# A change to a kernel

A Trainium2 kernel in raw Bass. Each change is traced through the code before it is run; then its result is given, and at the end why.

## The inputs

From the reference program:

~~~python
D_MODEL = 1024
BATCH = 1
SEQ = 256
DEPTH = 1
CHUNK = 64
EPS = 1e-6
GLA_HEADS = 4
GLA_DK = 64
GLA_DV = 128
GLA_GATE_RANK = 16
GLA_GATE_TAU = 16.0
GLA_GATE_BIAS_INIT = 2.0
ATT_HEADS = 8
ATT_DH = 64
N_BACK_CHUNKS = 8
BAND_CHUNKS = N_BACK_CHUNKS + 1
REL_CLIP = 256
MASK_VALUE = -1e30
N_EXPERTS = 32
TOP_K = 4
D_FF = D_MODEL
SWIGLU_ALPHA = 1.702
SWIGLU_LIMIT = 7.0
MOE_BLOCK = 256
GLA_QK_W = GLA_HEADS * GLA_DK
GLA_V_W = GLA_HEADS * GLA_DV
ATT_W = ATT_HEADS * ATT_DH
MIX_W = GLA_V_W + ATT_W
IN_SIZES = (GLA_QK_W, GLA_QK_W, GLA_V_W, GLA_GATE_RANK, GLA_V_W, ATT_W, ATT_W, ATT_W)
IN_W = sum(IN_SIZES)
IN_SPLITS = [int(s) for s in np.cumsum(IN_SIZES)[:-1]]
kernel_name = "hybrid_gla_bandattn_moe_block"
_drawn_inputs = setup_inputs
def setup_inputs(seed: int = 0) -> dict:
    key = jax.random.key(seed)
    ks = jax.random.split(key, 17)
    f32 = jnp.float32
    L, D = DEPTH, D_MODEL
    nrm = lambda k, shape, s: jax.random.normal(k, shape, f32) * s
    return {
        "x": nrm(ks[0], (BATCH, SEQ, D), 1.0),
        "norm1_g": 1.0 + nrm(ks[1], (L, D), 0.02),
        "w_in": nrm(ks[2], (L, D, IN_W), D ** -0.5),
        "gla_gate_up": nrm(ks[3], (L, GLA_GATE_RANK, GLA_QK_W), GLA_GATE_RANK ** -0.5),
        "gla_gate_bias": GLA_GATE_BIAS_INIT + nrm(ks[4], (L, GLA_QK_W), 0.1),
        "gla_norm_g": 1.0 + nrm(ks[5], (L, GLA_DV), 0.02),
        "q_norm_g": 1.0 + nrm(ks[6], (L, ATT_DH), 0.02),
        "k_norm_g": 1.0 + nrm(ks[7], (L, ATT_DH), 0.02),
        "rel_bias": nrm(ks[8], (L, ATT_HEADS, 2 * REL_CLIP + 1), 0.3),
        "w_out": nrm(ks[9], (L, MIX_W, D), MIX_W ** -0.5),
        "norm2_g": 1.0 + nrm(ks[10], (L, D), 0.02),
        "router_w": nrm(ks[11], (L, D, N_EXPERTS), D ** -0.5),
        "router_b": nrm(ks[12], (L, N_EXPERTS), 0.01),
        "moe_w_in": nrm(ks[13], (L, N_EXPERTS, D, 2 * D_FF), D ** -0.5),
        "moe_b_in": nrm(ks[14], (L, N_EXPERTS, 2 * D_FF), 0.01),
        "moe_w_out": nrm(ks[15], (L, N_EXPERTS, D_FF, D), D_FF ** -0.5),
        "moe_b_out": nrm(ks[16], (L, N_EXPERTS, D), 0.01),
    }
def setup_inputs(seed=0):
    import zlib
    import numpy as np
    out = dict(_drawn_inputs(seed))
    spreads = {}
    factors = {'q_norm_g': 3.012,
     'k_norm_g': 8.0,
     'moe_b_in': 8.0,
     'moe_b_out': 8.0,
     'gla_norm_g': 2.912,
     'router_b': 2.815}
    for name, (base, spread) in spreads.items():
        noise = np.random.default_rng([zlib.crc32(name.encode()), seed]).standard_normal(out[name].shape)
        drawn = base * np.exp(spread * noise) if base else spread * noise
        out[name] = __import__('jax').numpy.asarray(drawn.astype(out[name].dtype))
    for name, factor in factors.items():
        out[name] = (out[name] * factor).astype(out[name].dtype)
    return out
~~~

## The kernel

This version passes the check below. Parts that the changes do not touch are left out, as marked.

~~~python
from contextlib import ExitStack
import concourse.bass as bass
from concourse import mybir
P = 128
D = 1024
S = 256
T = S // P
CHUNK = 64
NCH = S // CHUNK
KD = D // P
EPS = 1e-6
GH, GDK, GDV, GRANK, GTAU = 4, 64, 128, 16, 16.0
AH, ADH = 8, 64
REL_CLIP = 256
MASK_VALUE = -1e30
NE, TOPK, F = 32, 4, 1024
ALPHA, LIMIT = 1.702, 7.0
GROUP = 512
UNITS = 4
SPLITS = 3
AQ, AK, AV, GQK, GV, OG = range(6)
GROUP_COL = (1552, 2064, 2576, 0, 512, 1040)
LR_COL = 1024
SLOTS = 64
ROUNDS = S // SLOTS
PAIRS = 2
EPI = 2 * PAIRS
ITERS = NE // EPI
CHUNK_F = 2048
RING = 16
JOB_CHUNKS = 2 * KD + KD
ITER_CHUNKS = PAIRS * JOB_CHUNKS
EXTRA = 4
FIRST_EXTRA = RING - EXTRA
F32 = mybir.dt.float32
F32R = mybir.dt.float32r
# ... lines 37 to 39 left out
ALU = mybir.AluOpType
ACT = mybir.ActivationFunctionType
AX = mybir.AxisListType.X
def build(nc, x, norm1_g, w_in, gla_gate_up, gla_gate_bias, gla_norm_g, q_norm_g, k_norm_g,
          rel_bias, w_out, norm2_g, router_w, router_b, moe_w_in, moe_b_in, moe_w_out,
          moe_b_out, out):
    with ExitStack() as ctx:
        def sb(name, shape, dt=F32):
            return ctx.enter_context(nc.sbuf_tensor(name, shape, dt))
        def sem(name):
            return ctx.enter_context(nc.semaphore(name))
        with nc.sbuf_tensor("split_parts", [P, 5 * CHUNK_F], F32R) as split_parts:
            parts = split_parts[:, :]
        ring = sb("ring", [P, RING, CHUNK_F])
        acc = sb("acc", [P, T, D])
        area = sb("area", [P, 15104])
        bias_parts = sb("bias_parts", [P, 3 * D], BF16)
        ident = sb("ident", [P, P])
        later = sb("later", [P, P])
        before = sb("before", [P, P])
# ... lines 60 to 63 left out
        expert_iota = sb("expert_iota", [P, NE])
        expert_diff = sb("expert_diff", [P, P])
        pair_first = sb("pair_first", [P, NE // 2])
        gains = sb("gains", [P, 19])
        w_router = sb("w_router", [P, KD, NE])
        b_router = sb("b_router", [P, NE])
        stat = sb("stat", [P, 128])
        gates = sb("gates", [P, T, NE])
# ... lines 72 to 79 left out
        def part(base, off, *dims):
            n = 1
            for d in dims:
                n *= d
            v = base[:, off:off + n]
            if len(dims) == 1:
                return v
            names = "abc"[:len(dims)]
            return v.rearrange("p (%s) -> p %s" % (" ".join(names), " ".join(names)),
                               **{c: d for c, d in zip(names, dims)})
        def split_part(off, *dims):
            return part(parts, off, *dims)
# ... lines 92 to 108 left out
        w_lr = part(area, o + 6400, KD, GRANK)
        gate_up = area[0:GRANK + 1, o + 6528:o + 6784]
        params = part(area, o + 6784, P)
        spare = ring[:, :, :].rearrange("p s f -> p (s f)")
        A0 = 6 * CHUNK_F
        scores = [part(spare, A0, AH, P), part(spare, A0 + 1024, AH, S)]
        probT = [part(spare, A0 + 3072, AH, S), part(spare, A0 + 5120, AH, P)]
        rel = [part(spare, A0 + 6144, AH, P), part(spare, A0 + 7168, AH, S)]
        att_qT = part(spare, A0 + 9216, AH // 2, S)
        att_kT = part(spare, A0 + 10240, AH // 2, S)
        square = part(spare, A0 + 11264, 2 * GROUP)
        b_in_raw = part(spare, 5 * CHUNK_F, 2 * D)
        b_out_raw = part(area, o + 4096, D)
        bias_rest = part(area, o + 5120, D)
        w_buf = [part(spare, (12 + 2 * (g % 2)) * CHUNK_F, KD, GROUP) for g in range(6)]
        w_out_sb = part(spare, 12 * CHUNK_F, KD, D)
        extra = [part(area, at, CHUNK_F) for at in (2048, 0, 11264, 9216)]
        glu_c = part(area, 0, 2, GROUP)
        sig = part(area, 1024, 2, GROUP)
        lin_c = part(area, 2048, 2, GROUP)
        act_t = part(area, 3072, 2, GROUP)
        h2_parts = [part(area, 4096 + 1024 * i, 1024).bitcast(BF16).rearrange("p (t d) -> p t d", t=T)
                    for i in range(3)]
# ... lines 132 to 138 left out
        pick = [part(area, 13632 + 128 * i, 128).bitcast(BF16).rearrange("p (t s) -> p t s", t=T)
                for i in range(PAIRS)]
# ... lines 141 to 145 left out
        bank = [ctx.enter_context(nc.psum_tensor(f"bank{i}", [P, 512], F32)) for i in range(8)]
        g1_in, g1_turned, g1_ready = map(sem, ("g1_in", "g1_turned", "g1_ready"))
        x_in0, params_in, small_in, rel_in, bias_in = map(sem, ("x_in0", "params_in", "small_in", "rel_in", "bias_in"))
# ... lines 149 to 156 left out
        pool_step, ident_ready, consts_ready, bias_split = map(sem, ("pool_step", "ident_ready", "consts_ready", "bias_split"))
# ... lines 158 to 160 left out
        params_turned, gains_ready = map(sem, ("params_turned", "gains_ready"))
# ... lines 162 to 178 left out
        att_mixed, mix_psum, x1_ready = map(sem, ("att_mixed", "mix_psum", "x1_ready"))
        sq2, root2, rstd2 = map(sem, ("sq2", "root2", "rstd2"))
        part0_ready, rest_ready, part1_ready, h2_ready = map(
            sem, ("part0_ready", "rest_ready", "part1_ready", "h2_ready"))
# ... lines 183 to 191 left out
        hiddenT_psum, hiddenT_ready, gatherT_psum, gatherT_ready = map(
            sem, ("hiddenT_psum", "hiddenT_ready", "gatherT_psum", "gatherT_ready"))
        y_psum, y_ready, comb_psum, comb_added = map(sem, ("y_psum", "y_ready", "comb_psum", "comb_added"))
        G1, G2, GN, GQ, GK = 0, KD, 2 * KD, 2 * KD + 1, 2 * KD + 2
        block = ctx.enter_context(nc.Block())
        def flag_column(quad, rnd):
            return (rnd - 1) * ITERS + quad
        def all_rounds(eng, run, no_more=None):
# ... lines 200 to 223 left out
        def _(sp):
            for t in range(T):
                sp.dma_start(acc[:, t, :], x[0, t * P:(t + 1) * P, :]).then_inc(x_in[t], 16)
            def load_group(g):
                c = GROUP_COL[g]
                sp.dma_start(w_buf[g], w_in[0, :, c:c + GROUP].rearrange("(k p) n -> p k n", p=P))\
                    .then_inc(w_in_full[g], 16)
            def fill(buf, full, quad, c):
                job, r = divmod(c, JOB_CHUNKS)
                if r < 2 * KD:
                    k, e = divmod(r, 2)
                    src = moe_w_in[0, bass.ds(quad * EPI + 2 * job + e, 1), k * P:(k + 1) * P, :]
                    dst = buf.rearrange("p (a f) -> p a f", a=1)
                    src = src.rearrange("a p f -> p a f")
                else:
                    rows, e = divmod(r - 2 * KD, 2)
                    src = moe_w_out[0, bass.ds(quad * EPI + 2 * job + e, 1), 2 * P * rows:2 * P * (rows + 1), :]
                    src = src.rearrange("a (p b) d -> p a (b d)", b=2)
                    dst = buf.rearrange("p (a f) -> p a f", a=1)
                sp.dma_start(dst, src).then_inc(full, 16)
            def fill_ring(slot, quad, c):
                fill(ring[:, slot, :], ring_full[slot], quad, c)
            def fill_extra(i):
                fill(extra[i], extra_full[i], 0, FIRST_EXTRA + i)
            for i in range(4):
# ... lines 249 to 251 left out
                    .then_inc(w_first_full[i], 16)
            load_group(AK)
            sp.dma_start(params[8:16, :], norm2_g[0].rearrange("(k p) -> k p", p=P)).then_inc(params_in, 16)
            sp.dma_start(params[16:17, :], gla_norm_g).then_inc(params_in, 16)
            for row, g in ((17, q_norm_g), (18, k_norm_g)):
                for b in range(2):
                    sp.dma_start(params[row:row + 1, b * 64:b * 64 + 64], g).then_inc(params_in, 16)
            sp.dma_start(w_lr[:, :, :], w_in[0, :, LR_COL:LR_COL + GRANK].rearrange("(k p) n -> p k n", p=P))\
                .then_inc(small_in, 16)
# ... lines 261 to 270 left out
            for i in range(3):
                rows = slice(32 * i, 32 * i + 32)
                sp.dma_start(b_in_raw[rows, :], moe_b_in[0]).then_inc(bias_in, 16)
                sp.dma_start(b_out_raw[rows, :], moe_b_out[0]).then_inc(bias_in, 16)
            def load_w_out(b):
                sp.dma_start(w_out_sb[:, 4 * b:4 * b + 4, :],
                             w_out[0, b * 512:(b + 1) * 512, :].rearrange("(k p) n -> p k n", p=P))\
                    .then_inc(w_out_full[b], 16)
            for g in (AV, GQK, GV, OG):
                sp.wait_ge(w_low_ready, UNITS * (g - 1))
                load_group(g)
            sp.wait_ge(bias_split, 1)
            fill_ring(5, 0, 5)
            for b in range(2):
                sp.wait_ge(w_low_ready, UNITS * (GV + b + 1))
                load_w_out(b)
            sp.wait_ge(units_used, UNITS * 6)
            for slot in range(5):
                fill_ring(slot, 0, slot)
            sp.wait_ge(gla_summed, 2)
            sp.wait_ge(att_psum, 2)
            for slot in range(6, 12):
                fill_ring(slot, 0, slot)
            fill_extra(0)
            sp.wait_ge(glaT_psum, 2)
            fill_extra(2)
            sp.wait_ge(att_mixed, 1)
            for slot in range(14, RING):
                fill_ring(slot, 0, slot + RING)
            sp.wait_ge(mix_psum, 4)
            fill_extra(1)
            for slot in range(12, 14):
                fill_ring(slot, 0, slot + RING)
            sp.wait_ge(h2_ready, 2)
            fill_extra(3)
            def run(it, quad, rnd):
                first = isinstance(it, int)
                for c in range(RING if first else 0, ITER_CHUNKS):
                    if first and FIRST_EXTRA + RING <= c < 2 * RING:
                        continue
                    sp.wait_ge(chunks_used, it * ITER_CHUNKS + c - RING + 1)
                    fill_ring(c % RING, quad, c)
            def store(n):
                dh, t = divmod(n, 2)
                cols = slice(dh * GROUP, (dh + 1) * GROUP)
                sp.dma_start(out[0, t * P:(t + 1) * P, cols], acc[:, t, cols]).then_inc(out_stored, 16)
            def store_after_round_0():
                for n in range(4):
                    sp.wait_ge(comb_added, 4 * PAIRS * ITERS - 3 + n)
                    store(n)
# ... lines 321 to 329 left out
        def _(pool):
            steps = [0]
            def step(ins):
                steps[0] += 1
                ins.then_inc(pool_step, 1)
                pool.wait_ge(pool_step, steps[0])
# ... lines 336 to 363 left out
            for n in range(3):
# ... lines 365 to 370 left out
                if n < 2:
                    step(ins)
            ins.then_inc(bias_split, 1)
        @block.scalar
        def _(act):
            act.dma_start(params[0:8, :], norm1_g[0].rearrange("(k p) -> k p", p=P)).then_inc(g1_in, 16)
            units = [0]
            def high_parts(count):
                for n in range(units[0], units[0] + count):
                    g, i = divmod(n, UNITS)
                    act.wait_ge(w_in_full[g] if g else w_first_full[i], 16)
                    if n >= SPLITS:
                        act.wait_ge(units_used, n - SPLITS + 1)
                    act.activation(w_high[n % SPLITS], w_buf[g][:, 2 * i:2 * i + 2, :], ACT.Copy)\
                        .then_inc(w_high_ready, 1)
                units[0] += count
            def hT_high_part(n):
                half, t = divmod(n, 2)
                act.wait_ge(hT_written, n + 1)
                act.activation(hT_high[:, 4 * half:4 * half + 4, t * P:(t + 1) * P],
                               hT[:, 4 * half:4 * half + 4, t * P:(t + 1) * P], ACT.Copy)\
                    .then_inc(hT_high_ready, 1)
# ... lines 393 to 409 left out
            def project_out(g):
                act.wait_ge(units_used, UNITS * (g + 1))
                for t in range(T):
                    act.activation(proj[:, t, g * GROUP:(g + 1) * GROUP], bank[4 + 2 * (g % 2) + t][:, :],
                                   ACT.Copy, scale=stat[:, t:t + 1]).then_inc(proj_ready, 1)
            def squares(g):
                act.wait_ge(proj_ready, 2 * g + 2)
                if g:
                    act.wait_ge(qk_summed, 2 * g)
                for t in range(T):
                    act.activation(square[:, t * GROUP:(t + 1) * GROUP], proj[:, t, g * GROUP:(g + 1) * GROUP],
                                   ACT.Square).then_inc(qk_squared, 1)
                act.wait_ge(qk_summed, 2 * g + 2)
                act.activation(stat[:, 32 + 16 * g:48 + 16 * g], stat[:, 64 + 16 * g:80 + 16 * g], ACT.Sqrt,
                               bias=eps[:, 0:1], scale=1.0 / ADH).then_inc(qk_root, 1)
# ... lines 425 to 439 left out
            for n in range(4):
# ... lines 441 to 443 left out
                act.activation(dst[:, 2 * (n % 2):2 * (n % 2) + 2, :],
                               bank[n][:, :].rearrange("p (a b) -> p a b", a=2), ACT.Copy,
                               scale=gains[:, gain:gain + 1]).then_inc(qkT_ready, 1)
            high_parts(4)
            project_out(GQK)
# ... lines 449 to 451 left out
            def exps(t):
                act.wait_ge(max_ready, t + 1)
                for h in range(AH):
                    ins = act.activation(scores[t][:, h, :], scores[t][:, h, :], ACT.Exp,
                                         bias=stat[:, 8 + 8 * t + h:9 + 8 * t + h],
                                         accum_out=stat[:, 96 + 8 * t + h:97 + 8 * t + h])
                ins.then_inc(exp_ready, 1)
# ... lines 459 to 481 left out
            act.wait_ge(proj_ready, 12)
            act.wait_ge(bias_split, 1)
            act.activation(out_gate, proj[:, :, 5 * GROUP:6 * GROUP], ACT.Sigmoid).then_inc(gate_sig, 1)
            for n in range(4):
# ... lines 486 to 500 left out
            for n in range(2):
                act.wait_ge(glaT_psum, n + 1)
                act.activation(mixT[:, 2 * n:2 * n + 2, :], bank[4 + n][:, :].rearrange("p (a b) -> p a b", a=2),
                               ACT.Copy, scale=gains[:, GN:GN + 1]).then_inc(glaT_ready, 1)
            for t in range(T):
                act.wait_ge(x1_ready, (2, 4)[t])
# ... lines 507 to 516 left out
                act.wait_ge(rest_ready, t + 1)
                act.activation(h2_parts[1][:, t, :], h2_rest, ACT.Copy).then_inc(part1_ready, 1)
            for t in range(T):
                act.wait_ge(top_ready, t + 1)
                act.activation(top_exp[:, t, :], top_val[:, t, 0:TOPK], ACT.Exp, bias=stat[:, 4 + t:5 + t])\
                    .then_inc(top_expd, 1)
            def run(it, quad, rnd):
                for a in range(PAIRS):
                    j = it * PAIRS + a
                    for hf in range(2):
                        act.wait_ge(glu_clipped, 2 * j + hf + 1)
                        act.activation(sig[:, hf, :], glu_c[:, hf, :], ACT.Sigmoid, scale=ALPHA)\
                            .then_inc(sig_ready, 1)
                    for hf in range(2):
                        act.wait_ge(hiddenT_psum, 2 * j + hf + 1)
                        act.activation(actT[:, 4 * hf:4 * hf + 4, :],
                                       bank[4 + hf][:, :].rearrange("p (a b) -> p a b", a=4), ACT.Copy)\
                            .then_inc(hiddenT_ready, 1)
                    act.wait_ge(gatherT_psum, j + 1)
                    act.activation(gatherT, bank[0][:, 0:S], ACT.Copy).then_inc(gatherT_ready, 1)
                    for dh in range(2):
                        act.wait_ge(y_psum, 2 * j + dh + 1)
                        act.activation(y_sb[:, dh, :], bank[6 + dh][:, :], ACT.Copy).then_inc(y_ready, 1)
            all_rounds(act, run)
        @block.vector
        def _(dve):
            steps = [0]
            def step(ins):
                steps[0] += 1
                ins.then_inc(vec_step, 1)
                dve.wait_ge(vec_step, steps[0])
            dve.wait_ge(g1_turned, 1)
            dve.tensor_copy(gains[:, 0:KD], bank[6][:, 0:KD]).then_inc(g1_ready, 1)
            dve.wait_ge(g1_ready, 1)
            units = [0]
            def low_parts(count):
                for n in range(units[0], units[0] + count):
                    g, i = divmod(n, UNITS)
                    dve.wait_ge(w_high_ready, n + 1)
                    dve.tensor_tensor(w_low[n % SPLITS], w_buf[g][:, 2 * i:2 * i + 2, :], w_high[n % SPLITS],
                                      ALU.subtract)\
                        .then_inc(w_low_ready, 1)
                units[0] += count
            def hT_quarter(n):
                half, t = divmod(n, 2)
                dve.wait_ge(hT_psum, n + 1)
                g = gains[:, G1 + 4 * half:G1 + 4 * half + 4].unsqueeze(2)
                dve.tensor_tensor(hT[:, 4 * half:4 * half + 4, t * P:(t + 1) * P],
                                  bank[2 * t + half][:, :].rearrange("p (c s) -> p c s", c=4),
                                  g.to_broadcast([P, 4, P]), ALU.mult).then_inc(hT_written, 1)
            def hT_low_part(n):
                half, t = divmod(n, 2)
                dve.wait_ge(hT_high_ready, n + 1)
                at = slice(4 * half, 4 * half + 4), slice(t * P, (t + 1) * P)
                dve.tensor_tensor(hT_low[:, at[0], at[1]], hT[:, at[0], at[1]], hT_high[:, at[0], at[1]],
                                  ALU.subtract).then_inc(hT_low_ready, 1)
# ... lines 573 to 583 left out
            dve.reciprocal(stat[:, 0:2], stat[:, 2:4]).then_inc(rstd1, 1)
            low_parts(2)
            dve.wait_ge(params_turned, 1)
            dve.tensor_copy(gains[:, KD:], bank[7][:, KD:19]).then_inc(gains_ready, 1)
            low_parts(2)
            def normalise(g):
                for t in range(T):
                    dve.wait_ge(qk_squared, 2 * g + t + 1)
                    dve.tensor_reduce(stat[:, 64 + 16 * g + 8 * t:72 + 16 * g + 8 * t],
                                      square[:, t * GROUP:(t + 1) * GROUP].rearrange("p (h d) -> p h d", h=AH),
                                      AX, ALU.add).then_inc(qk_summed, 1)
                dve.wait_ge(qk_root, g + 1)
                r = stat[:, 32 + 16 * g:48 + 16 * g]
                step(dve.reciprocal(r, r))
                for t in range(T):
                    v = proj[:, t, g * GROUP:(g + 1) * GROUP].rearrange("p (h d) -> p h d", h=AH)
                    rs = stat[:, 32 + 16 * g + 8 * t:40 + 16 * g + 8 * t].unsqueeze(2)
                    dve.tensor_tensor(v, v, rs.to_broadcast([P, AH, ADH]), ALU.mult).then_inc(qk_normed, 1)
# ... lines 602 to 605 left out
            dve.wait_ge(small_in, 80)
            dve.wait_ge(gains_ready, 1)
            dve.tensor_tensor(w_router[:, :, :], w_router[:, :, :],
                              gains[:, G2:G2 + KD].unsqueeze(2).to_broadcast([P, KD, NE]), ALU.mult)\
# ... lines 610 to 633 left out
            def scale_probs(t):
                dve.wait_ge(exp_ready, t + 1)
                r = stat[:, 96 + 8 * t:104 + 8 * t]
                step(dve.reciprocal(r, r))
                dve.tensor_tensor(scores[t], scores[t], r.unsqueeze(2).to_broadcast([P, AH, P * (t + 1)]), ALU.mult)\
                    .then_inc(prob_ready, 1)
# ... lines 640 to 679 left out
            for t in range(T):
# ... lines 681 to 685 left out
                ins.then_inc(gla_normed, 1)
            def residual(t, dh):
                dve.wait_ge(mix_psum, 2 * t + dh + 1)
                v = acc[:, t, dh * GROUP:(dh + 1) * GROUP]
                dve.tensor_tensor(v, bank[(6, 7, 0, 1)[2 * t + dh]][:, :], v, ALU.add).then_inc(x1_ready, 1)
            def x1_turned(t):
                dve.wait_ge(x1T_psum, 2 * t + 2)
                dve.tensor_copy(x1T[:, 4:8, t * P:(t + 1) * P], bank[3 + 2 * t][:, :].rearrange("p (a b) -> p a b", a=4))\
                    .then_inc(x1T_dve, 1)
            def rms(t):
                dve.wait_ge(root2, t + 1)
                dve.reciprocal(stat[:, t:t + 1], stat[:, 2 + t:3 + t]).then_inc(rstd2, 1)
            def split_rest(t):
                dve.wait_ge(part0_ready, t + 1)
                dve.scalar_tensor_tensor(h2_rest, acc[:, t, :], stat[:, t:t + 1], h2_parts[0][:, t, :],
                                         ALU.mult, ALU.subtract).then_inc(rest_ready, 1)
            def split_last(t):
                dve.wait_ge(part1_ready, t + 1)
                dve.tensor_tensor(h2_parts[2][:, t, :], h2_rest, h2_parts[1][:, t, :], ALU.subtract)\
                    .then_inc(h2_ready, 1)
            def choose(t):
                dve.wait_ge(logit_psum, t + 1)
# ... lines 708 to 718 left out
                dve.tensor_reduce(mask[:, t, :], onehot[:, TOPK * t:TOPK * (t + 1), :].rearrange("p k e -> p e k"),
                                  AX, ALU.add).then_inc(mask_ready, 1)
            def pick_biases(a, quad):
                dve.tensor_scalar(bias_pick[a], expert_diff[:, :], pair_first[:, bass.ds(quad * PAIRS + a, 1)], None,
                                  ALU.is_equal).then_inc(bias_pick_ready, 1)
# ... lines 724 to 746 left out
            def find_rounds():
                step(dve.tensor_reduce(counts[0:1, 32:40], bank[5][0:1, 0:NE].rearrange("p (q e) -> p q e", e=EPI),
                                       AX, ALU.max))
                for r in range(1, ROUNDS):
                    dve.tensor_scalar(flags[0:1, flag_column(0, r):flag_column(0, r) + ITERS], counts[0:1, 32:40],
                                      float(SLOTS * r), None, ALU.is_gt)
                step(dve.tensor_reduce(counts[0:1, 40:41], counts[0:1, 32:40], AX, ALU.max))
                dve.tensor_scalar(flags[0:1, 24:25], counts[0:1, 40:41], float(SLOTS), None, ALU.is_gt)\
                    .then_inc(flags_ready, 1)
            def spread_gates():
# ... lines 757 to 768 left out
                step(ins)
            def route(j, a, quad, rnd, gated):
                for e in range(2):
                    for t in range(T):
                        n = quad * EPI + 2 * a + e
                        at = slot_of[:, t, rnd, bass.ds(n, 1)]
                        if gated:
                            ins = dve.tensor_scalar(pick_gated[a][:, t, e * SLOTS:(e + 1) * SLOTS], slot_iota[:, :],
                                                    at, gates[:, t, bass.ds(n, 1)], ALU.is_equal, ALU.mult)
                        else:
                            ins = dve.tensor_scalar(pick[a][:, t, e * SLOTS:(e + 1) * SLOTS], slot_iota[:, :],
                                                    at, None, ALU.is_equal)
                ins.then_inc(gated_ready if gated else route_ready, 1)
            def packed(j, a, halves=(0, 1)):
                for n in halves:
                    dve.wait_ge(pack_psum, 2 * j + n + 1)
                    g = gains[:, G2 + 4 * n:G2 + 4 * n + 4].unsqueeze(2)
                    dve.tensor_tensor(xeT[a][:, 4 * n:4 * n + 4, :], bank[6 + n][:, :].rearrange("p (c s) -> p c s", c=4),
                                      g.to_broadcast([P, 4, P]), ALU.mult).then_inc(pack_ready, 1)
            def hidden(j):
                for hf in range(2):
                    dve.wait_ge(hidden_psum, 4 * j + 2 * hf + 1)
                    dve.tensor_scalar(glu_c[:, hf, :], bank[hf][:, :], LIMIT, None, ALU.min).then_inc(glu_clipped, 1)
                    dve.wait_ge(hidden_psum, 4 * j + 2 * hf + 2)
                    dve.tensor_scalar(lin_c[:, hf, :], bank[2 + hf][:, :], LIMIT, -LIMIT, ALU.min, ALU.max)\
                        .then_inc(lin_clipped, 1)
                for hf in range(2):
                    dve.wait_ge(sig_ready, 2 * j + hf + 1)
                    dve.tensor_tensor(sig[:, hf, :], glu_c[:, hf, :], sig[:, hf, :], ALU.mult).then_inc(glu_ready, 1)
                    dve.wait_ge(glu_ready, 2 * j + hf + 1)
                    dve.scalar_tensor_tensor(act_t[:, hf, :], lin_c[:, hf, :], 1.0, sig[:, hf, :], ALU.add, ALU.mult)\
                        .then_inc(hidden_ready, 1)
            def combine(j):
                for n in range(4):
                    dh, t = divmod(n, 2)
                    dve.wait_ge(comb_psum, 3 * j + max(n, 1))
                    v = acc[:, t, dh * GROUP:(dh + 1) * GROUP]
                    dve.tensor_tensor(v, bank[4 + n][:, :], v, ALU.add).then_inc(comb_added, 1)
            def run(it, quad, rnd):
                j = it * PAIRS
                first = isinstance(it, int)
                if not first:
                    dve.wait_ge(comb_psum, 3 * j)
                    pick_biases(0, quad)
                route(j, 0, quad, rnd, False)
                if first:
                    packed(0, 0, (0,))
                    spread_gates()
                    find_rounds()
                pick_biases(1, quad)
                route(j + 1, 1, quad, rnd, False)
                route(j, 0, quad, rnd, True)
                route(j + 1, 1, quad, rnd, True)
                packed(j, 0, (1,) if first else (0, 1))
                hidden(j)
                packed(j + 1, 1)
                combine(j)
                hidden(j + 1)
                combine(j + 1)
# ... lines 828 to 830 left out
        def _(pe):
            pe.wait_ge(ident_ready, 1)
            pe.wait_ge(g1_in, 16)
            pe.transpose(bank[6][:, 0:KD], params[0:KD, :], ident[0:KD, 0:KD]).then_inc(g1_turned, 1)
            for half in range(2):
                for t in range(T):
# ... lines 837 to 841 left out
            def project(g, middle=None):
                if g >= 2:
                    pe.wait_ge(proj_ready, 2 * (g - 1))
                if g == 1:
                    pe.wait_ge(gains_ready, 1)
                for i in range(UNITS):
                    if i == 2 and middle:
                        middle()
                    n = g * UNITS + i
                    pe.wait_ge(w_low_ready, n + 1)
                    high, low = w_high[n % SPLITS], w_low[n % SPLITS]
                    for t in range(T):
                        if g == 0:
                            pe.wait_ge(hT_low_ready, 2 * (i // 2) + t + 1)
                        for kk in range(2):
                            k = 2 * i + kk
                            for h, w in ((hT_high, high), (hT_high, low), (hT_low, high)):
                                ins = pe.matmul(bank[4 + 2 * (g % 2) + t][:, :], h[:, k, t * P:(t + 1) * P], w[:, kk, :],
                                                start=(k == 0 and w is high and h is hT_high),
                                                stop=(k == KD - 1 and h is hT_low))
                    ins.then_inc(units_used, 1)
            project(AQ)
            pe.wait_ge(params_in, 16 * 6)
            pe.transpose(bank[7][:, 0:19], params[0:19, :], ident[0:19, 0:19]).then_inc(params_turned, 1)
            project(AK)
            pe.wait_ge(small_in, 80)
            for t in range(T):
# ... lines 869 to 872 left out
            def turn_low_rank():
                pe.wait_ge(low_rank_ready, 2)
                for t in range(T):
                    ins = pe.transpose(bank[1][0:GRANK, t * P:(t + 1) * P], low_rank[:, t, :], ident[:, :])
                ins.then_inc(lrT_psum, 1)
# ... lines 878 to 966 left out
            for n in range(NCH):
# ... lines 968 to 972 left out
                if c:
                    ins.then_inc(gla_psum, 1)
            def mix(t, first_k, cols=(0, 1)):
                for dh in cols:
                    for k in range(first_k, first_k + 4):
                        ins = pe.matmul(bank[(6, 7, 0, 1)[2 * t + dh]][:, :], mixT[:, k, t * P:(t + 1) * P],
                                        w_out_sb[:, k, dh * GROUP:(dh + 1) * GROUP], start=(k == 4), stop=(k == 3))
                    if first_k == 0:
                        ins.then_inc(mix_psum, 1)
                    elif t == 1 and dh == 1:
                        ins.then_inc(att_mixed, 1)
            def turn_x1(t, half):
                pe.wait_ge(x1_ready, 2 * t + half + 1)
                for k in range(4 * half, 4 * half + 4):
                    ins = pe.transpose(bank[2 + 2 * t + half][:, (k % 4) * P:(k % 4 + 1) * P],
                                       acc[:, t, k * P:(k + 1) * P], ident[:, :])
                ins.then_inc(x1T_psum, 1)
            def logits(t):
                pe.wait_ge(x1T_act, t + 1)
                for k in range(KD):
                    if k == 4:
                        pe.wait_ge(x1T_dve, t + 1)
                    ins = pe.matmul(bank[6 + t][:, 0:NE], x1T[:, k, t * P:(t + 1) * P], w_router[:, k, :],
                                    start=(k == 0), stop=(k == KD - 1))
                ins.then_inc(logit_psum, 1)
# ... lines 998 to 1027 left out
            def pack(j, a, first, halves=(0, 1)):
                pe.wait_ge(route_ready, j + 1)
                if first:
                    pe.wait_ge(h2_ready, 2)
                elif a == 0:
                    pe.wait_ge(comb_added, 4 * j)
                for c in range(4 * halves[0], 4 * halves[-1] + 4):
                    for t in range(T):
                        for i in range(3):
                            ins = pe.matmul(bank[6 + c // 4][:, (c % 4) * P:(c % 4 + 1) * P],
                                            h2_parts[i][:, t, c * P:(c + 1) * P], pick[a][:, t, :],
                                            start=(t == 0 and i == 0), stop=(t == T - 1 and i == 2))
                            if a == 1 and c == 0 and t == 0 and i == 0:
                                ins.then_inc(chunks_used, 1)
                    if c % 4 == 3:
                        ins.then_inc(pack_psum, 1)
            def chunk(c, first):
                return extra[c - FIRST_EXTRA] if first and FIRST_EXTRA <= c < RING else ring[:, c % RING, :]
            def arrived(it, c, first):
                if first and FIRST_EXTRA <= c < RING:
                    pe.wait_ge(extra_full[c - FIRST_EXTRA], 16)
                    return
                fills = c // RING + (1 if c % RING < FIRST_EXTRA else 0)
                pe.wait_ge(ring_full[c % RING], it * (16 * (ITER_CHUNKS // RING)) + 16 * fills)
            def hidden_bias(j, a, first):
                pe.wait_ge(bias_pick_ready, j + 1)
                if first:
                    pe.wait_ge(bias_split, 1)
                    pe.wait_ge(x1_ready, 4)
                    pe.wait_ge(x1T_act, 1)
# ... lines 1058 to 1064 left out
            def up(it, j, a, first):
# ... lines 1066 to 1068 left out
                for k in range(KD):
                    if first and k == KD // 2:
                        pack(j, 0, True, (1,))
                    if k % (KD // 2) == 0:
                        pe.wait_ge(pack_ready, 2 * j + 1 + 2 * k // KD)
                    c = a * JOB_CHUNKS + 2 * k
                    arrived(it, c, first)
                    arrived(it, c + 1, first)
                    for n in (0, 2, 1, 3):
                        for e in range(2):
                            ins = pe.matmul(bank[n][64 * e:64 * e + 64, :], xeT[a][:, k, 64 * e:64 * e + 64],
                                            chunk(c + e, first)[:, n * GROUP:(n + 1) * GROUP],
                                            start=False, stop=(k == KD - 1), skip_group_check=True)
                            if n == 3 and (e == 0 or k < KD - 1):
                                ins.then_inc(chunks_used, 1)
                        if k == KD - 1:
                            ins.then_inc(hidden_psum, 1)
            def turn(j, a, first):
                if not first:
                    pe.wait_ge(comb_added, 4 * j)
                for hf in range(2):
                    pe.wait_ge(hidden_ready, 2 * j + hf + 1)
                    for i in range(4):
                        pair, b = divmod(i, 2)
                        ins = pe.transpose(bank[4 + hf][:, i * P:(i + 1) * P],
                                           act_t[:, hf, 2 * P * pair + b:2 * P * (pair + 1):2], ident[:, :])
                        if a == 1 and hf == 0 and i == 0:
                            ins.then_inc(chunks_used, 1)
                    ins.then_inc(hiddenT_psum, 1)
# ... lines 1098 to 1101 left out
            def down(it, j, a, first):
# ... lines 1103 to 1106 left out
                    pe.matmul(bank[6 + dh][:, :], bias_pick[a], bias_parts[:, c0:c0 + GROUP],
                              start=True, stop=False, skip_group_check=True)
                for k in range(KD):
                    rows, b = divmod(k, 2)
                    c = a * JOB_CHUNKS + 2 * KD + 2 * rows
                    if b == 0:
                        arrived(it, c, False)
                        arrived(it, c + 1, False)
                    for dh in range(2):
                        for e in range(2):
                            f = b * D + dh * GROUP
                            ins = pe.matmul(bank[6 + dh][64 * e:64 * e + 64, :], actT[:, k, 64 * e:64 * e + 64],
                                            ring[:, (c + e) % RING, f:f + GROUP], start=False, stop=(k == KD - 1),
                                            skip_group_check=True)
                            if b == 1 and dh == 1 and (e == 0 or k < KD - 1):
                                ins.then_inc(chunks_used, 1)
                        if k == KD - 1:
                            ins.then_inc(y_psum, 1)
            def spread(j):
                pe.wait_ge(gatherT_ready, j + 1)
                for n in range(4):
                    dh, t = divmod(n, 2)
                    pe.wait_ge(y_ready, 2 * j + 1 + dh)
                    ins = pe.matmul(bank[4 + n][:, :], gatherT[:, t * P:(t + 1) * P], y_sb[:, dh, :],
                                    start=True, stop=True)
                    ins.then_inc(comb_psum if n else chunks_used, 1)
            def run(it, quad, rnd):
                first = isinstance(it, int)
                j = it * PAIRS
                if not first:
                    pack(j, 0, False)
                up(it, j, 0, first)
                pack(j + 1, 1, False)
                turn(j, 0, first)
                down(it, j, 0, first)
                spread(j)
                up(it, j + 1, 1, False)
                turn(j + 1, 1, False)
                down(it, j + 1, 1, False)
                spread(j + 1)
            all_rounds(pe, run)
_INS = ['x', 'norm1_g', 'w_in', 'gla_gate_up', 'gla_gate_bias', 'gla_norm_g', 'q_norm_g', 'k_norm_g',
        'rel_bias', 'w_out', 'norm2_g', 'router_w', 'router_b', 'moe_w_in', 'moe_b_in', 'moe_w_out', 'moe_b_out']
_OUTS = [((1, S, D), 'float32')]
def kernel(**inputs):
# ... lines 1152 to 1157 left out
    for name in _INS:
        a = _np.ascontiguousarray(inputs[name])
        arrays[f"in_{name}_dram"] = a
        args.append(nc.dram_tensor(f"in_{name}_dram", a.shape, _mybir.dt.from_np(a.dtype), kind="ExternalInput").ap())
    for i, (shape, dtype) in enumerate(_OUTS):
        dt = _mybir.dt.from_np(_np.dtype(dtype))
        args.append(nc.dram_tensor(f"out_{i}_dram", shape, dt, kind="ExternalOutput").ap())
# ... lines 1165 to 1168 left out
~~~

## The check

Each version is built for the chip and then run in the instruction-level simulator with its race detector on. The run must end, and the outputs must be finite and agree with the reference within bounds. A version can fail by a data race, a semaphore race, a deadlock, NaN or inf, wrong values, a read of memory that it has not written, or a refusal by the build. The simulator fills memory that was never written with NaN and refuses most reads of bytes that still belong to an earlier tile.

## Change 1, to the kernel above

~~~diff
--- before.py
+++ after.py
@@ -26,11 +26,14 @@
 PAIRS = 2
 EPI = 2 * PAIRS
 ITERS = NE // EPI
-CHUNK_F = 2048
-RING = 16
-JOB_CHUNKS = 2 * KD + KD
+SPARE_F = 2048
+ROWS_IN, ROWS_OUT = 2, 4
+CHUNK_F = ROWS_IN * 2 * F
+RING = 8
+IN_CHUNKS = 2 * KD // ROWS_IN
+JOB_CHUNKS = IN_CHUNKS + 2 * KD // ROWS_OUT
 ITER_CHUNKS = PAIRS * JOB_CHUNKS
-EXTRA = 4
+EXTRA = 2
 FIRST_EXTRA = RING - EXTRA
 F32 = mybir.dt.float32
 F32R = mybir.dt.float32r
@@ -48,7 +51,7 @@
             return ctx.enter_context(nc.sbuf_tensor(name, shape, dt))
         def sem(name):
             return ctx.enter_context(nc.semaphore(name))
-        with nc.sbuf_tensor("split_parts", [P, 5 * CHUNK_F], F32R) as split_parts:
+        with nc.sbuf_tensor("split_parts", [P, 5 * SPARE_F], F32R) as split_parts:
             parts = split_parts[:, :]
         ring = sb("ring", [P, RING, CHUNK_F])
         acc = sb("acc", [P, T, D])
@@ -64,7 +67,7 @@
         expert_iota = sb("expert_iota", [P, NE])
         expert_diff = sb("expert_diff", [P, P])
         pair_first = sb("pair_first", [P, NE // 2])
-        gains = sb("gains", [P, 19])
+        gains = sb("gains", [P, 19 + KD])
         w_router = sb("w_router", [P, KD, NE])
         b_router = sb("b_router", [P, NE])
         stat = sb("stat", [P, 128])
@@ -109,20 +112,21 @@
         w_lr = part(area, o + 6400, KD, GRANK)
         gate_up = area[0:GRANK + 1, o + 6528:o + 6784]
         params = part(area, o + 6784, P)
+        row_gains = area[32:36, o + 6528:o + 6784]
         spare = ring[:, :, :].rearrange("p s f -> p (s f)")
-        A0 = 6 * CHUNK_F
+        A0 = 6 * SPARE_F
         scores = [part(spare, A0, AH, P), part(spare, A0 + 1024, AH, S)]
         probT = [part(spare, A0 + 3072, AH, S), part(spare, A0 + 5120, AH, P)]
         rel = [part(spare, A0 + 6144, AH, P), part(spare, A0 + 7168, AH, S)]
         att_qT = part(spare, A0 + 9216, AH // 2, S)
         att_kT = part(spare, A0 + 10240, AH // 2, S)
         square = part(spare, A0 + 11264, 2 * GROUP)
-        b_in_raw = part(spare, 5 * CHUNK_F, 2 * D)
+        b_in_raw = part(spare, 5 * SPARE_F, 2 * D)
         b_out_raw = part(area, o + 4096, D)
         bias_rest = part(area, o + 5120, D)
-        w_buf = [part(spare, (12 + 2 * (g % 2)) * CHUNK_F, KD, GROUP) for g in range(6)]
-        w_out_sb = part(spare, 12 * CHUNK_F, KD, D)
-        extra = [part(area, at, CHUNK_F) for at in (2048, 0, 11264, 9216)]
+        w_buf = [part(spare, (12 + 2 * (g % 2)) * SPARE_F, KD, GROUP) for g in range(6)]
+        w_out_sb = part(spare, 12 * SPARE_F, KD, D)
+        extra = [part(area, at, CHUNK_F) for at in (0, 9216)]
         glu_c = part(area, 0, 2, GROUP)
         sig = part(area, 1024, 2, GROUP)
         lin_c = part(area, 2048, 2, GROUP)
@@ -192,7 +196,7 @@
         hiddenT_psum, hiddenT_ready, gatherT_psum, gatherT_ready = map(
             sem, ("hiddenT_psum", "hiddenT_ready", "gatherT_psum", "gatherT_ready"))
         y_psum, y_ready, comb_psum, comb_added = map(sem, ("y_psum", "y_ready", "comb_psum", "comb_added"))
-        G1, G2, GN, GQ, GK = 0, KD, 2 * KD, 2 * KD + 1, 2 * KD + 2
+        G1, G2, GN, GQ, GK, G2ROW = 0, KD, 2 * KD, 2 * KD + 1, 2 * KD + 2, 2 * KD + 3
         block = ctx.enter_context(nc.Block())
         def flag_column(quad, rnd):
             return (rnd - 1) * ITERS + quad
@@ -230,17 +234,17 @@
                     .then_inc(w_in_full[g], 16)
             def fill(buf, full, quad, c):
                 job, r = divmod(c, JOB_CHUNKS)
-                if r < 2 * KD:
+                if r < IN_CHUNKS:
                     k, e = divmod(r, 2)
-                    src = moe_w_in[0, bass.ds(quad * EPI + 2 * job + e, 1), k * P:(k + 1) * P, :]
-                    dst = buf.rearrange("p (a f) -> p a f", a=1)
-                    src = src.rearrange("a p f -> p a f")
+                    rows = slice(k * ROWS_IN * P, (k + 1) * ROWS_IN * P)
+                    src = moe_w_in[0, bass.ds(quad * EPI + 2 * job + e, 1), rows, :]
+                    src = src.rearrange("a (p b) f -> p a (b f)", b=ROWS_IN)
                 else:
-                    rows, e = divmod(r - 2 * KD, 2)
-                    src = moe_w_out[0, bass.ds(quad * EPI + 2 * job + e, 1), 2 * P * rows:2 * P * (rows + 1), :]
-                    src = src.rearrange("a (p b) d -> p a (b d)", b=2)
-                    dst = buf.rearrange("p (a f) -> p a f", a=1)
-                sp.dma_start(dst, src).then_inc(full, 16)
+                    k, e = divmod(r - IN_CHUNKS, 2)
+                    rows = slice(k * ROWS_OUT * P, (k + 1) * ROWS_OUT * P)
+                    src = moe_w_out[0, bass.ds(quad * EPI + 2 * job + e, 1), rows, :]
+                    src = src.rearrange("a (p b) d -> p a (b d)", b=ROWS_OUT)
+                sp.dma_start(buf.rearrange("p (a f) -> p a f", a=1), src).then_inc(full, 16)
             def fill_ring(slot, quad, c):
                 fill(ring[:, slot, :], ring_full[slot], quad, c)
             def fill_extra(i):
@@ -252,6 +256,7 @@
                     .then_inc(w_first_full[i], 16)
             load_group(AK)
             sp.dma_start(params[8:16, :], norm2_g[0].rearrange("(k p) -> k p", p=P)).then_inc(params_in, 16)
+            sp.dma_start(row_gains, norm2_g[0].rearrange("(k n) -> k n", k=4)).then_inc(params_in, 16)
             sp.dma_start(params[16:17, :], gla_norm_g).then_inc(params_in, 16)
             for row, g in ((17, q_norm_g), (18, k_norm_g)):
                 for b in range(2):
@@ -279,30 +284,25 @@
             for g in (AV, GQK, GV, OG):
                 sp.wait_ge(w_low_ready, UNITS * (g - 1))
                 load_group(g)
-            sp.wait_ge(bias_split, 1)
-            fill_ring(5, 0, 5)
             for b in range(2):
                 sp.wait_ge(w_low_ready, UNITS * (GV + b + 1))
                 load_w_out(b)
             sp.wait_ge(units_used, UNITS * 6)
-            for slot in range(5):
+            sp.wait_ge(bias_split, 1)
+            for slot in range(3):
                 fill_ring(slot, 0, slot)
             sp.wait_ge(gla_summed, 2)
             sp.wait_ge(att_psum, 2)
-            for slot in range(6, 12):
+            for slot in range(3, 6):
                 fill_ring(slot, 0, slot)
+            sp.wait_ge(att_mixed, 1)
+            fill_ring(7, 0, 7 + RING)
+            sp.wait_ge(mix_psum, 4)
             fill_extra(0)
+            fill_ring(6, 0, 6 + RING)
             sp.wait_ge(glaT_psum, 2)
-            fill_extra(2)
-            sp.wait_ge(att_mixed, 1)
-            for slot in range(14, RING):
-                fill_ring(slot, 0, slot + RING)
-            sp.wait_ge(mix_psum, 4)
+            sp.wait_ge(h2_ready, 2)
             fill_extra(1)
-            for slot in range(12, 14):
-                fill_ring(slot, 0, slot + RING)
-            sp.wait_ge(h2_ready, 2)
-            fill_extra(3)
             def run(it, quad, rnd):
                 first = isinstance(it, int)
                 for c in range(RING if first else 0, ITER_CHUNKS):
@@ -584,7 +584,7 @@
             dve.reciprocal(stat[:, 0:2], stat[:, 2:4]).then_inc(rstd1, 1)
             low_parts(2)
             dve.wait_ge(params_turned, 1)
-            dve.tensor_copy(gains[:, KD:], bank[7][:, KD:19]).then_inc(gains_ready, 1)
+            dve.tensor_copy(gains[:, KD:], bank[7][:, KD:19 + KD]).then_inc(gains_ready, 1)
             low_parts(2)
             def normalise(g):
                 for t in range(T):
@@ -782,7 +782,7 @@
             def packed(j, a, halves=(0, 1)):
                 for n in halves:
                     dve.wait_ge(pack_psum, 2 * j + n + 1)
-                    g = gains[:, G2 + 4 * n:G2 + 4 * n + 4].unsqueeze(2)
+                    g = gains[:, G2ROW + 4 * n:G2ROW + 4 * n + 4].unsqueeze(2)
                     dve.tensor_tensor(xeT[a][:, 4 * n:4 * n + 4, :], bank[6 + n][:, :].rearrange("p (c s) -> p c s", c=4),
                                       g.to_broadcast([P, 4, P]), ALU.mult).then_inc(pack_ready, 1)
             def hidden(j):
@@ -861,8 +861,11 @@
                                                 stop=(k == KD - 1 and h is hT_low))
                     ins.then_inc(units_used, 1)
             project(AQ)
-            pe.wait_ge(params_in, 16 * 6)
-            pe.transpose(bank[7][:, 0:19], params[0:19, :], ident[0:19, 0:19]).then_inc(params_turned, 1)
+            pe.wait_ge(params_in, 16 * 7)
+            pe.transpose(bank[7][:, 0:19], params[0:19, :], ident[0:19, 0:19])
+            for b in range(ROWS_IN):
+                ins = pe.transpose(bank[7][:, G2ROW + b:G2ROW + KD:ROWS_IN], row_gains[:, b::ROWS_IN], ident[32:36, 32:36])
+            ins.then_inc(params_turned, 1)
             project(AK)
             pe.wait_ge(small_in, 80)
             for t in range(T):
@@ -1032,10 +1035,12 @@
                 elif a == 0:
                     pe.wait_ge(comb_added, 4 * j)
                 for c in range(4 * halves[0], 4 * halves[-1] + 4):
+                    rows, b = divmod(c, ROWS_IN)
+                    cols = slice(rows * ROWS_IN * P + b, (rows + 1) * ROWS_IN * P, ROWS_IN)
                     for t in range(T):
                         for i in range(3):
                             ins = pe.matmul(bank[6 + c // 4][:, (c % 4) * P:(c % 4 + 1) * P],
-                                            h2_parts[i][:, t, c * P:(c + 1) * P], pick[a][:, t, :],
+                                            h2_parts[i][:, t, cols], pick[a][:, t, :],
                                             start=(t == 0 and i == 0), stop=(t == T - 1 and i == 2))
                             if a == 1 and c == 0 and t == 0 and i == 0:
                                 ins.then_inc(chunks_used, 1)
@@ -1071,15 +1076,18 @@
                         pack(j, 0, True, (1,))
                     if k % (KD // 2) == 0:
                         pe.wait_ge(pack_ready, 2 * j + 1 + 2 * k // KD)
-                    c = a * JOB_CHUNKS + 2 * k
-                    arrived(it, c, first)
-                    arrived(it, c + 1, first)
+                    rows, b = divmod(k, ROWS_IN)
+                    c = a * JOB_CHUNKS + 2 * rows
+                    if b == 0:
+                        arrived(it, c, first)
+                        arrived(it, c + 1, first)
                     for n in (0, 2, 1, 3):
                         for e in range(2):
+                            f = b * 2 * F + n * GROUP
                             ins = pe.matmul(bank[n][64 * e:64 * e + 64, :], xeT[a][:, k, 64 * e:64 * e + 64],
-                                            chunk(c + e, first)[:, n * GROUP:(n + 1) * GROUP],
+                                            chunk(c + e, first)[:, f:f + GROUP],
                                             start=False, stop=(k == KD - 1), skip_group_check=True)
-                            if n == 3 and (e == 0 or k < KD - 1):
+                            if b == ROWS_IN - 1 and n == 3 and (e == 0 or k < KD - 1):
                                 ins.then_inc(chunks_used, 1)
                         if k == KD - 1:
                             ins.then_inc(hidden_psum, 1)
@@ -1089,9 +1097,7 @@
                 for hf in range(2):
                     pe.wait_ge(hidden_ready, 2 * j + hf + 1)
                     for i in range(4):
-                        pair, b = divmod(i, 2)
-                        ins = pe.transpose(bank[4 + hf][:, i * P:(i + 1) * P],
-                                           act_t[:, hf, 2 * P * pair + b:2 * P * (pair + 1):2], ident[:, :])
+                        ins = pe.transpose(bank[4 + hf][:, i * P:(i + 1) * P], act_t[:, hf, i::ROWS_OUT], ident[:, :])
                         if a == 1 and hf == 0 and i == 0:
                             ins.then_inc(chunks_used, 1)
                     ins.then_inc(hiddenT_psum, 1)
@@ -1107,8 +1113,8 @@
                     pe.matmul(bank[6 + dh][:, :], bias_pick[a], bias_parts[:, c0:c0 + GROUP],
                               start=True, stop=False, skip_group_check=True)
                 for k in range(KD):
-                    rows, b = divmod(k, 2)
-                    c = a * JOB_CHUNKS + 2 * KD + 2 * rows
+                    rows, b = divmod(k, ROWS_OUT)
+                    c = a * JOB_CHUNKS + IN_CHUNKS + 2 * rows
                     if b == 0:
                         arrived(it, c, False)
                         arrived(it, c + 1, False)
@@ -1118,7 +1124,7 @@
                             ins = pe.matmul(bank[6 + dh][64 * e:64 * e + 64, :], actT[:, k, 64 * e:64 * e + 64],
                                             ring[:, (c + e) % RING, f:f + GROUP], start=False, stop=(k == KD - 1),
                                             skip_group_check=True)
-                            if b == 1 and dh == 1 and (e == 0 or k < KD - 1):
+                            if b == ROWS_OUT - 1 and dh == 1 and (e == 0 or k < KD - 1):
                                 ins.then_inc(chunks_used, 1)
                         if k == KD - 1:
                             ins.then_inc(y_psum, 1)
~~~

### Trace

1. The hunks, in order.
- Constants: `CHUNK_F` = 4096, `RING` = 8, `IN_CHUNKS` = 8, `JOB_CHUNKS` = 12, `ITER_CHUNKS` = 24, `EXTRA` = 2, `FIRST_EXTRA` = 6, `SPARE_F` = 2048.
- `split_parts`: 5 × 2048 as before. `gains`: 27 columns.
- `row_gains` = `area[32:36, o+6528:o+6784]`; spare offsets use `SPARE_F`; `extra` at area 0 and 9216, 4096 long.
- `G2ROW` = 19.
- `fill`: chunks hold 2 rows of `moe_w_in` or 4 rows of `moe_w_out` per partition.
- One more DMA on `params_in`; the first fills and their waits are reordered.
- `gains` copy reads `bank[7][:, 8:27]`; `packed` uses `G2ROW`.
- PE: wait 16·7, two new transposes into `bank[7]`.
- `pack`, `up`, `turn`, `down`: strided columns, chunk indices, `chunks_used` conditions.

2. Space. The ring stays 8 × 4096 = 16 × 2048 floats. Only `gains` grows, by 32 bytes. `extra[1]` ends at 13312, as old 11264 + 2048 did.

3. Layout of the up projection. Chunk r = 2k'+e puts D row 256k'+2p+b at partition p, offset b·2048. In `pack`, c=3 gives rows 1, b 1, `cols` = slice(257, 512, 2): 128 elements, partition p is 256+1+2p. In `up`, k=3 reads chunk 2+e at f = 2048 + n·512, the same rows. For k=7: chunks 6 and 7, D rows 769+2p on both sides. They agree.

4. Gains. `row_gains[k, n]` = g[256k+n]. Transpose b reads `[4, 128]` and writes columns 19+b, 21+b, 23+b, 25+b, so column 19+2k+b, partition p holds g[256k+2p+b], which matches step 3. Columns 19..26 are all written before `params_turned`, carried by the last transpose; the Trainium skill, TensorE page, states that matmuls complete in program order, so the copy of 8:27 is covered. `params_in` counts 1+1+1+4 = 7 DMAs, 112. `row_gains` uses partitions 32..35; `gate_up` uses 0..16 of those columns, and `params` starts at o+6784.

5. Is the new transpose legal? Input and identity both start at partition 32, a legal tile row; `ident[32:36, 32:36]` is a 4×4 identity. The stepped output is fp32; the pairing fault in the Trainium skill's PSUM page concerns 1- and 2-byte elements.

6. Neighbours of the new transposes on PE. The instruction before them, `pe.transpose(bank[7][:, 0:19], params[0:19, :], ident[0:19, 0:19])`, has 19 rows at partition 0: row tile 0, 32 rows. The new ones have 4 rows at partition 32: row tile 1 of the same 32-row mode. All write `bank[7]`, partitions 0..127. Is anything between them? The diff removes `.then_inc(params_turned, 1)` from the first, and no `pe.wait_ge` stands between the three instructions. The Trainium skill, PSUM page, states that different row tiles cannot access one bank at the same time, that software must synchronise them, and that such writes into one bank × quadrant raise the collision error even so; disjoint columns do not help. Completion in program order does not keep the writes apart, since row tiles run concurrently. No line closes this: it is a PSUM bank conflict on `bank[7]`, met just after `project(AQ)` on every schedule.

7. Down projection. Chunk rows: F index 512k'+4p+b, offset b·1024. `turn` puts `act_t[:, hf, i::4]` in block 4hf+i: partition p is 512hf+4p+i. `down` k=5: rows 1, b 1, c = 8+2, f = 1024 + dh·512. Consistent; largest f end is 3·1024+1024 = 4096.

8. `chunks_used` count. `up`: b==1 at k = 1,3,5,7, two each, minus (k=7, e=1): 7, plus the deferred one in `pack` (a==1) or `turn` (a==1): 8. `down`: k = 3,7 give 2+1 = 3, plus `spread` n=0: 4. That is 12 per job, 24 per iteration, in chunk order. Each increment sits on the last read of its chunk (b last, n=3 last in `(0,2,1,3)`; dh=1).

9. SP loop, first trip. c runs 8..23, skipping 14, 15, which are prefilled by `fill_ring(6, 0, 14)` and `fill_ring(7, 0, 15)`. c=8 waits for 1 (chunk 0 used), slot 0. c=13 waits 6, slot 5. c=22 waits 15, chunk 14 used, slot 6. For it=1, c=0 waits 24−8+1 = 17, chunk 16 in slot 0. For it=7, c=23 waits 184, chunk 15 of that trip, slot 7.

10. `arrived`. c=0..5: fills 1; c=6,7 first trip: `extra_full`; c=8: 2; c=14: 1 on the first trip, its prefill; c=22: 2. Slots 0..5 get 3 fills per trip, 48 = 16·(24//8). Slots 6,7 get 2 on the first trip, then 3: at it=1, c=6 waits 48+0, the third fill, which is that chunk. No cycle: `down` job 0 needs chunks 8..11, released by values 1..4 from `up`; job 1's `up` needs 12..19, with 16 waiting for 9 from `down` job 0. No deadlock.

11. Removed and moved waits. Slots 0..2 cover spare 0..12288, including `b_in_raw` at 10240; they wait on `units_used` 24 and `bias_split`. Slots 3..5 cover old slots 6..11 under the same `gla_summed` and `att_psum` waits. Slot 7 is the upper half of `w_out_sb` (k=4..7), freed by `att_mixed`; slot 6 (k=0..3) follows `mix_psum` 4. `extra[0]` joins area 0..2048, formerly behind `mix_psum` 4, and 2048..4096, behind earlier waits: SP has passed both. `extra[1]` joins 9216.. (`h2_ready` 2) and 11264.. (`glaT_psum` 2); both waits precede it.

12. Reuse of `extra[0]` by `glu_c`, `sig`, `lin_c`, `act_t` (0..4096). Chunk 6 is read at k=6,7, e=0. `glu_c[:,0]` (0..512) is written after `hidden_psum` 1; those bytes were read at k=6. `lin_c[:,0]` is 2048..2560, read at k=7, n=0, f=2048; written after value 2. `glu_c[:,1]` is 512..1024, read at k=6. `lin_c[:,1]` 2560..3072, read at k=7, n=1, written after value 4. `sig` is 1024..2048, k=6 reads. `act_t` 3072..4096 is read at k=7, n=2,3, written after value 4 on the DVE queue. All ordered. What else overlaps 9216..13312 (such as `actT`, lines 132–138) is not all printed; before the change chunk 15 lay at 9216..11264 until k=7 and chunk 14 above it, the same lifetime.

13. The heads of `up`, `down`, `hidden_bias` and `all_rounds` are partly left out; nothing is assumed of them.

14. Weighing. Indices, counts and refill waits all close. The open finding is step 6: unsynchronised writes from two row tiles into `bank[7]`, early in the kernel and on every schedule. A build refusal of the stepped transpose output would come earlier, but no rule found forbids it for fp32. If the detector treats PE queue order as sufficient, the version passes, the next riskiest access being the `lin_c` write over `extra[0]`, closed by `dve.wait_ge(hidden_psum, 4 * j + 2 * hf + 2)`. The forecast is a PSUM bank conflict reported as a data race.

Verdict before the run: it fails with a data race (chance of passing: 36 in 100).

### Result

The version failed with a data race.

~~~text
PsumBankConflict: PSUM bank conflict (core 0): PE WRITE(bank7) and the earlier PE WRITE(bank7) both use PSUM bank 7, partitions 0-31, and nothing orders them: the earlier instruction is PE instruction #66 and engine PE is only synchronized with PE instructions through #29. PSUM collision: two Tensor Engine matmuls from different row tiles (stationary operands at SBUF partitions 0 and 32, tiling mode 32x128) write the same PSUM bank quadrant (partitions 0-127 and 0-127) without ordering. The PE array runs different row tiles of one tiling mode concurrently; on trn2 this is NRT error 1004 (PSUM_COLLISION) at 4 or more fp32 columns per matmul and silently wrong sums at 1-2 columns.
Prior Instruction I-3110 :  PE Matmult wait:S[params_in]>=112 out=[dt.float32@bank7_set:[[512, 128], [1, 19]]] in=[dt.float32@ident_set:[[128, 19], [1, 19]], dt.float32@area_set+14976:[[15104, 19], [1, 128]]] start_tensor_calc=True stop_tensor_calc=True is_transpose=True tile_size=(32, 128) tile_position=(0, 0) 
Current Instruction I-3111 :  PE Matmult out=[dt.float32@bank7_set+19:[[512, 128], [2, 4]]] in=[dt.float32@ident_set+4128:[[128, 4], [1, 4]], dt.float32@area_set+498048:[[15104, 4], [2, 128]]] start_tensor_calc=True stop_tensor_calc=True is_transpose=True tile_size=(32, 128) tile_position=(32, 0) 
~~~

## Trying a fix

Step 6 already names it: I-3110 at `tile_position=(0, 0)` and I-3111 at `(32, 0)` both write `bank[7]`, and PE is synchronised with PE only through #29, not #66. A repair must make PE wait for the completion of the 19-row transpose; `params_turned` can carry that.

~~~diff
--- before.py
+++ after.py
@@ -584,5 +584,5 @@
             dve.reciprocal(stat[:, 0:2], stat[:, 2:4]).then_inc(rstd1, 1)
             low_parts(2)
-            dve.wait_ge(params_turned, 1)
+            dve.wait_ge(params_turned, 2)
             dve.tensor_copy(gains[:, KD:], bank[7][:, KD:19 + KD]).then_inc(gains_ready, 1)
             low_parts(2)
@@ -863,5 +863,6 @@
             project(AQ)
             pe.wait_ge(params_in, 16 * 7)
-            pe.transpose(bank[7][:, 0:19], params[0:19, :], ident[0:19, 0:19])
+            pe.transpose(bank[7][:, 0:19], params[0:19, :], ident[0:19, 0:19]).then_inc(params_turned, 1)
+            pe.wait_ge(params_turned, 1)
             for b in range(ROWS_IN):
                 ins = pe.transpose(bank[7][:, G2ROW + b:G2ROW + KD:ROWS_IN], row_gains[:, b::ROWS_IN], ident[32:36, 32:36])
~~~

The new transposes start only after the first one's completion, and share row tile 1 between themselves. The second increment comes after PE's wait for 1, so it does not race with it; DVE now waits for 2 before copying columns 8 to 26. `project(AK)` writes `bank[7]` only behind `gains_ready`, so the return to full-height matmuls is ordered too. PE depends on no other engine here, so no cycle arises. The remaining risk is a later fault in left-out lines of `up`, `down` or `all_rounds`. Chance of passing: 84 in 100.

The patched version passed the check.

The patched version passed, so the build, values, counts and waits hold together in the simulator; it was not run on a chip. The patch cures the fault: PE waits for the 19-row transpose's completion before another row tile writes `bank[7]`. It gives up only the overlap of these transposes on PE. The wait is not the only repair, though the try says "must": operands of `row_gains` in row tile 0 would also do, but no free columns for them are shown.

## Why change 1 failed

The rule quoted in step 6 decides the case: two row tiles of one tiling mode may not write one bank × quadrant at once, and software must order them. Before the change, the `params` transpose had no neighbour from another row tile of its mode; `project(AQ)` writes banks 4 and 5, and `project(AK)` waits on `gains_ready`.

A chip would be harmed as well: the message gives error 1004 at four or more fp32 columns per matmul, and these write 19 and 4 (not run on a chip).

The trace in hindsight. The forecast was right, and for the reported cause, found in step 6. Step 10's "released by values 1..4 from `up`" holds, and step 8's "deferred one in `pack` (a==1) or `turn` (a==1): 8" and its totals recount correctly. Its sentence "Each increment sits on the last read of its chunk" is false for the deferred increments and for the one in `spread`: these sit on a later PE instruction, which is safe because matmuls complete in program order. The result settles step 14's doubts: the build accepts the stepped fp32 transpose output, and PE queue order is not taken as sufficient. The patched version leaves the lines of steps 3 and 7–12 untouched and passes. Step 12's "the same lifetime" holds for its end, k=7, by the printed old offsets of `extra`; some of what else overlaps 9216..13312 lies in left-out lines.

To carry over. When a change adds a transpose or matmul whose operands start at a new 32-partition row tile, check the other PE instructions of the same tiling mode: if another row tile writes the same PSUM bank and quadrant, with no wait for the earlier write's completion and no explicit drain between, they collide even on disjoint columns.
